# A change to a kernel

A Trainium2 kernel in raw Bass. Each change is traced through the code before it is run; then its result is given, and at the end why.

## The inputs

From the reference program:

~~~python
D_MODEL = 2048
BATCH = 1
SEQ = 256
DEPTH = 1
DEC_BATCH = 8
DEC_SEQ = 4
PAST_LEN = 2048
PAGE_SIZE = 128
RET_HEADS = 4
RET_DK = 256
RET_DV = 512
RET_CHUNK = 128
ROPE_BASE = 10000.0
RET_QK = RET_HEADS * RET_DK
RET_V = RET_HEADS * RET_DV
RWKV_HEADS = 16
RWKV_N = 64
RWKV_W = RWKV_HEADS * RWKV_N
DECAY_LORA = 64
AAA_LORA = 64
GATE_LORA = 160
SHIFT_W = 3 * RWKV_W + DECAY_LORA + AAA_LORA + GATE_LORA
D_FF = 5632
NORM_EPS = 1e-6
GN_EPS_RET = 1e-6
GN_EPS_RWKV = 64e-5
PROJ_W = 2 * RET_QK + 2 * RET_V + SHIFT_W + 2 * D_MODEL
Z_SPLITS = (RET_QK, 2 * RET_QK, 2 * RET_QK + RET_V, 2 * RET_QK + 2 * RET_V,
            2 * RET_QK + 2 * RET_V + SHIFT_W, 2 * RET_QK + 2 * RET_V + SHIFT_W + D_MODEL)
S_SPLITS = (RWKV_W, 2 * RWKV_W, 3 * RWKV_W, 3 * RWKV_W + DECAY_LORA, 3 * RWKV_W + DECAY_LORA + AAA_LORA)
kernel_name = "retention_rwkv7_gated_macaron_step"
_drawn_inputs = setup_inputs
def setup_inputs(seed: int = 0) -> dict:
    key = jax.random.key(seed)
    ks = jax.random.split(key, 32)
    f32 = jnp.float32
    L = DEPTH
    D = D_MODEL
    def nrm(k, shape, s):
        return jax.random.normal(k, shape, f32) * s
    return {
        "x_prompt": nrm(ks[0], (BATCH, SEQ, D), 1.0),
        "x_sample": nrm(ks[1], (DEC_BATCH, DEC_SEQ, D), 1.0),
        "state_ret": nrm(ks[2], (L, DEC_BATCH, RET_HEADS, RET_DK, RET_DV), 0.3),
        "state_rwkv": nrm(ks[3], (L, DEC_BATCH, RWKV_HEADS, RWKV_N, RWKV_N), 0.3),
        "state_shift": nrm(ks[4], (L, DEC_BATCH, SHIFT_W), 1.0),
        "norm_ffn1": 1.0 + nrm(ks[5], (L, D), 0.05),
        "ffn1_w_gu": nrm(ks[6], (L, D, 2 * D_FF), D ** -0.5),
        "ffn1_w_down": nrm(ks[7], (L, D_FF, D), D_FF ** -0.5),
        "norm_mix": 1.0 + nrm(ks[8], (L, D), 0.05),
        "w_in": nrm(ks[9], (L, D, PROJ_W), D ** -0.5),
        "w_ret_o": nrm(ks[10], (L, RET_V, D), RET_V ** -0.5),
        "rwkv_mu": jax.random.uniform(ks[11], (L, SHIFT_W), f32),
        "rwkv_w0": jax.random.uniform(ks[12], (L, RWKV_W), f32, -4.0, 0.0),
        "rwkv_w_up": nrm(ks[13], (L, DECAY_LORA, RWKV_W), 0.5 * DECAY_LORA ** -0.5),
        "rwkv_a0": nrm(ks[14], (L, RWKV_W), 0.5),
        "rwkv_a_up": nrm(ks[15], (L, AAA_LORA, RWKV_W), AAA_LORA ** -0.5),
        "rwkv_g_up": nrm(ks[16], (L, GATE_LORA, RWKV_W), GATE_LORA ** -0.5),
        "rwkv_k_k": 0.85 + nrm(ks[17], (L, RWKV_W), 0.05),
        "rwkv_k_a": 1.0 + nrm(ks[18], (L, RWKV_W), 0.05),
        "rwkv_r_k": nrm(ks[19], (L, RWKV_HEADS, RWKV_N), 0.1),
        "rwkv_ln_w": 1.0 + nrm(ks[20], (L, RWKV_W), 0.05),
        "rwkv_ln_b": nrm(ks[21], (L, RWKV_W), 0.01),
        "w_rwkv_o": nrm(ks[22], (L, RWKV_W, D), RWKV_W ** -0.5),
        "w_out": nrm(ks[23], (L, D, D), D ** -0.5),
        "norm_ffn2": 1.0 + nrm(ks[24], (L, D), 0.05),
        "ffn2_w_gu": nrm(ks[25], (L, D, 2 * D_FF), D ** -0.5),
        "ffn2_w_down": nrm(ks[26], (L, D_FF, D), D_FF ** -0.5),
        "norm_final": 1.0 + nrm(ks[27], (D,), 0.05),
    }
def setup_inputs(seed=0):
    import zlib
    import numpy as np
    out = dict(_drawn_inputs(seed))
    spreads = {}
    factors = {'rwkv_ln_w': 4.606, 'rwkv_ln_b': 25.687, 'norm_ffn2': 3.068}
    for name, (base, spread) in spreads.items():
        noise = np.random.default_rng([zlib.crc32(name.encode()), seed]).standard_normal(out[name].shape)
        drawn = base * np.exp(spread * noise) if base else spread * noise
        out[name] = __import__('jax').numpy.asarray(drawn.astype(out[name].dtype))
    for name, factor in factors.items():
        out[name] = (out[name] * factor).astype(out[name].dtype)
    return out
~~~

## The kernel

This version passes the check below. Parts that the changes do not touch are left out, as marked.

~~~python
from contextlib import ExitStack
import numpy as np
import concourse.bass as bass
from concourse import mybir
F32, F32R = mybir.dt.float32, mybir.dt.float32r
ALU, ACT = mybir.AluOpType, mybir.ActivationFunctionType
P = 128
D = 2048
KT = D // P
FF = 5632
HALF = FF // 2
HT = HALF // P
SEQ, SB, ST = 256, 8, 4
NS = SB * ST
T = SEQ + NS
RH, DK, DV = 4, 256, 512
VT = DV // P
RW = 1024
PAIRS = RW // P
N = 64
CH = 64
BLK = 2048
# ... lines 23 to 31 left out
C_KD = C_QD + SB * NS
C_KA0, C_KB0, C_KS, C_V1, C_V2, C_K1, C_K2 = (C_KD + n for n in (2, 4, 6, 7, 8, 9, 10))
C_FOLD = C_KD + 11
LEVELS = (2, 4, 8, 16, 32)
NB = 9
# ... lines 37 to 42 stand in the diff
PARTS = 16
LINES, APART, LOW_APART = 256, 144, 48
LOW_AT = (3, 10)
FIRST_MIX = (2, 5, 8, 11, 14)
RET_PE = ("turned", "scores", "cross0", "kv_s00", "kv_s01", "o_prompt", "kv0", "kv1", "cross1", "kv_s10", "kv_s11", "o_turned",
          "norm")
# ... lines 49 to 62 left out
RET_GAPS = (("turned", 2.0), ("scores", 3.2), ("kv_s0", 0.8), ("kv_s1", 2.2), ("kv_s2", 2.2), ("kv1", 6.9),
            ("kv_s3", 0.8), ("kv_s4", 2.1), ("kv_s5", 1.3), ("o_turned", 1.7), ("summed", 1.4), ("norm", 0.6))
# ... lines 65 to 80 left out
def build(nc, d):
    with ExitStack() as ctx:
# ... lines 83 to 89 left out
        def sem(name):
            return ctx.enter_context(nc.semaphore(name))
        psum = ctx.enter_context(nc.psum_tensor("psum", [P, 8, 512], F32))
# ... lines 93 to 112 left out
        mean_w = sb("mean_w", [P, P])
# ... lines 114 to 117 left out
        g_hi, g_lo = halves_of("g", HT)
        gate = sb("gate", [P, 2, T])
        prod = sb("prod", [P, 2, T])
        sq = sb("sq", [P, 2, T])
        sum_sq = sb("sum_sq", [P, 2, T])
        scale = sb("scale", [P, T])
# ... lines 124 to 131 left out
        mix = place[0]
# ... lines 133 to 257 left out
        used = sem("used")
# ... lines 259 to 264 left out
        x_made, gained, gained_lo = sem("x_made"), sem("gained"), sem("gained_lo")
# ... lines 266 to 269 left out
        squares, mean_made, root_made = sem("squares"), sem("mean_made"), sem("root_made")
        normed, normed_hi, normed_lo = sem("normed"), sem("normed_hi"), sem("normed_lo")
# ... lines 272 to 289 left out
        gate_back = [sem("gate_back0"), sem("gate_back1")]
        s_landed = [sem(f"s_landed{i}") for i in range(SLOTS)]
        s_sent = [sem(f"s_sent{i}") for i in range(SLOTS)]
        s_new = sem("s_new")
        rp_sent = sem("rp_sent")
# ... lines 295 to 300 stand in the diff
        def is_first(i):
            return isinstance(i, int) and i == 0
        def wait(eng, s, value):
            if not (isinstance(value, int) and value <= 0):
                eng.wait_ge(s, value)
        def loop(eng, count, body):
            body(0)
            if count > 1:
                with eng.Fori(1, count) as i:
                    body(i)
        class Chain:
            def __init__(self, eng, s):
                self.eng, self.s, self.n, self.base = eng, s, 0, 0
            def do(self, ins, wait=True):
                ins.then_inc(self.s, 1)
                self.n += 1
                if wait:
                    self.eng.wait_ge(self.s, self.base + self.n)
            def loop(self, count, body, per=None):
                before = self.n
                body(0)
                per, start = self.n - before if per is None else per, self.n
                if count > 1:
                    with self.eng.Fori(1, count) as i:
                        self.base = (i - 1) * per
                        body(i)
                        assert self.n - start == per, (self.n - start, per)
                    self.base, self.n = 0, start + per * (count - 1)
        taken = [0, 0]
        def phase(nb, npairs, times):
            b, g = taken
            taken[0] += nb * times
            taken[1] += npairs * times
            return b, g
        ffn = []
        for n in range(2):
# ... lines 337 to 343 left out
            ffn.append([(phase(4, 2, HT // 2), phase(8, 2, 4)) for _ in range(2)])
        next_ph = (mix_ph[0] + MIX_BLOCKS, mix_ph[1] + MIX_PAIRS)
        DOWN = HT * P // 2
# ... lines 347 to 374 left out
        def _(sp):
            def load(n, first, src, cols=BLK):
                wait(sp, lo_made, n * 2 + 2 * (first - 1))
                sp.dma_start(raw[:, first % 2, 0:cols], src).then_inc(raw_landed[first % 2], 16)
            def run(ph, times, src, widths, begun=0):
# ... lines 380 to 383 left out
                loop(sp, times, body)
            def feed(n, gu, down):
                for f in range(2):
                    run(ffn[n][f][0], HT // 2, gu[f], [BLK] * 4, 2 if n == f == 0 else 0)
                    run(ffn[n][f][1], 4, down[f], [DOWN] * 8)
            def load_x(n):
                sp.dma_start(x[:, 4 * n:4 * n + 4, :], d["x"][:, 4 * n:4 * n + 4, :]).then_inc(x_landed[n], 16)
            sp.dma_start(gains[:], d["gains"]).then_inc(gains_landed, 16)
            load_x(0)
            first = d["gu1"][0, 0, 0]
            sp.dma_start(raw[:, 0, 0:BLK // 2], first[:, 0:BLK // 2]).then_inc(half_landed, 16)
            sp.dma_start(raw[:, 0, BLK // 2:], first[:, BLK // 2:]).then_inc(raw_landed[0], 16)
# ... lines 396 to 400 left out
            run(lora_ph, 1, d["w_lora"], [BLK, BLK])
            run(mix_ph, RH, d["w_mix"], [BLK] * MIX_BLOCKS)
            def store_gate(j):
                sp.wait_ge(gate_z_made, j + 1)
                sp.dma_start(d["gates"][j // PAIRS, j % PAIRS // 2, j % 2], gate_z[:, j % 2, :, :]).then_inc(gate_z_sent[j % 2], 16)
            for n in range(GATE_BLOCKS):
                load(0, gates_ph[0] + n, d["w_gates"][n])
                if n >= 5 and n % 2:
                    store_gate((n - 5) // 2)
            for j in range(2):
                load(0, ret_o_ph[0] + j, d["w_ro"][0, j])
                store_gate(GATE_PAIRS - 2 + j)
            for j in range(2, 4):
                load(0, ret_o_ph[0] + j, d["w_ro"][0, j])
            mixing_over(sp)
            def load_gate(i, j, n):
                wait(sp, gate_used, i * 2 + (n * PAIRS + j - 1))
                sp.dma_start(gate_m[:, j, :, :], d["gates"][n, i, j]).then_inc(gate_back[j], 16)
            def ret_o(i):
                for j in range(4):
                    if not is_first(i):
                        load(i * 4, ret_o_ph[0] + j, d["w_ro"][i, j])
                    if j % 2 == 0:
                        load_gate(i, j // 2, 0)
            loop(sp, PAIRS // 2, ret_o)
            def rw_o(i):
                for j in range(2):
                    load(i * 2, rw_o_ph[0] + j, d["w_wo"][i, j])
                    load_gate(i, j, 1)
# ... lines 430 to 437 stand in the diff
        def _(pe):
            def products(out, wh, wl, xh, xl, start, stop):
# ... lines 440 to 446 stand in the diff
                u = 0
                for jj in range(j, j + nblk):
                    pe.wait_ge(lo_made, i * (2 * bs) + (2 * (b0 + jj) + (1 if halves else 2)))
                    slot = (b0 + jj) % 2
                    col = 0
                    for n in range(per):
                        if halves and n == per // 2:
# ... lines 454 to 460 stand in the diff
                        mm = products(psum[0:w, 2 * ((g0 + g) % 2) + m, 0:T],
                                      w_hi[:, slot, col:col + w], w_lo[:, slot, col:col + w],
                                      hi[:, k, :], lo[:, k, :], k == 0, k == nk - 1)
                        col += w
                        u += 1
                    mm.then_inc(used, 1)
            def norm(r):
                pe.wait_ge(squares, max(2 * r, 1))
                for k in range(2):
                    mm = pe.matmul(psum[:, 4, 0:T], mean_w[:, :], sum_sq[:, k, :], start=(k == 0), stop=(r == 0 and k == 1))
                if r:
                    pe.wait_ge(squares, 2 * r + 1)
                    for k in range(2):
                        mm = pe.matmul(psum[:, 4, 0:T], mean_w[:, :], sq[:, k, :], start=False, stop=(k == 1))
                mm.then_inc(mean_made, 1)
# ... lines 476 to 480 left out
            def mean(r):
                def run():
                    if r == 0:
                        pe.wait_ge(loaded, 16 * LOADS)
                    norm(r)
                return run
            def break_in():
                for k in range(1):
                    pe.matmul(psum[:, 4, 0:T], mean_w[:, :], sum_sq[:, k, :], start=(k == 0), stop=(k == 0))
            def feed(n):
                for f in range(2):
                    up_ph, down_ph = (*ffn[n][f][0], 4, 2), (*ffn[n][f][1], 8, 2)
                    def up(i):
                        enter = is_first(i) and f == 0
                        second = isinstance(i, int) and i == 1 and (n, f) != (1, 0)
                        pair(i, up_ph, 0, 0, 2, KT, h_hi, h_lo, ready=gained_by(2 * n) if enter else None, halves=is_first(i) and (f == 1 or n == 0))
                        pair(i, up_ph, 2, 1, 2, KT, h_hi, h_lo, between=break_in if second else mean(2 * n) if enter else None,
                             unit=8 if n or second else 16)
                    up(0)
                    up(1)
# ... lines 501 to 511 stand in the diff
                bank = 2 * ((lora_ph[1] + 1) % 2)
                pe.wait_ge(psum_free[(lora_ph[1] + 1) % 2], (lora_ph[1] + 1) // 2)
                pe.wait_ge(lora_gained, 1)
                for n in range(KT // 4):
# ... lines 516 to 521 left out
            def projections(i):
                for n in range(MIX_BLOCKS):
                    for q in range(PARTS):
# ... lines 525 to 530 left out
                        hi, lo = (xg_hi, xg_lo) if n < 6 else (h_hi, h_lo)
                        piece(i, (*mix_ph, MIX_BLOCKS, MIX_PAIRS), n, q, hi, lo)
            def piece(i, ph, n, q, hi=h_hi, lo=h_lo):
                b0, g0, bs, gs = ph
# ... lines 535 to 542 left out
                for u in range(16 // PARTS * q, 16 // PARTS * (q + 1)):
                    k, m = (u, 0) if single else divmod(16 * (n % 2) + u, 2)
                    mm = products(psum[:, 2 * (g % 2) + m, 0:T], w_hi[:, slot, u * P:(u + 1) * P],
                                  w_lo[:, slot, u * P:(u + 1) * P], hi[:, k, :], lo[:, k, :], k == 0, k == KT - 1)
                if q == PARTS - 1:
                    mm.then_inc(used, 1)
            def transpose(out, in_, n=P):
                return pe.transpose(out, in_, ident[0:n, 0:n])
            def retention(h, weave):
# ... lines 552 to 581 left out
                def cross(half, bank):
                    for e in range(2):
                        for pr in range(2):
                            pe.wait_ge(s_landed[2 * e + pr], h * (16 * SB // SLOTS) + 16 * (half + 1))
# ... lines 586 to 601 left out
                pe.sem_inc(parted, 1)
# ... lines 603 to 605 left out
                pe.sem_inc(parted, 1)
# ... lines 607 to 629 left out
                pe.sem_inc(parted, 1)
# ... lines 631 to 633 left out
                pe.sem_inc(parted, 1)
# ... lines 635 to 645 left out
            halves = (slice(0, 64), slice(64, P))
# ... lines 647 to 650 left out
            def rwkv(i, weave):
# ... lines 652 to 655 left out
                def mixed(q):
# ... lines 657 to 694 left out
                    pe.sem_inc(parted, 1)
# ... lines 696 to 710 left out
                    pe.sem_inc(parted, 1)
# ... lines 712 to 721 left out
                pe.sem_inc(parted, 1)
# ... lines 723 to 742 left out
                for s in LEVELS:
# ... lines 744 to 747 left out
                    pe.sem_inc(parted, 1)
# ... lines 749 to 758 left out
                    pe.sem_inc(parted, 1)
# ... lines 760 to 771 left out
                pe.sem_inc(parted, 1)
# ... lines 773 to 795 left out
                for c in range(4):
# ... lines 797 to 800 left out
                    else:
# ... lines 802 to 804 left out
                        pe.sem_inc(parted, 1)
# ... lines 806 to 816 left out
                    pe.sem_inc(parted, 1)
# ... lines 818 to 843 left out
                pe.sem_inc(parted, 1)
# ... lines 845 to 853 left out
                pe.sem_inc(parted, 1)
# ... lines 855 to 870 left out
                pe.sem_inc(parted, 1)
                for c in range(1, 4):
                    for q in range(2):
                        for v in halves:
                            cols = slice(c * CH, (c + 1) * CH)
# ... lines 876 to 901 left out
            def ret_o(i):
                for j in range(2):
                    pair(i, (*ret_o_ph, 4, 2), 2 * j, j, 2, KT, or_hi, or_lo,
                         ready=(lambda k: (o_lo, k + 1)) if is_first(i) and j == 0 else None)
            loop(pe, PAIRS // 2, ret_o)
            def rw_o(i):
                for j in range(2):
                    pair(i, (*rw_o_ph, 2, 2), j, j, 1, PAIRS, ow_hi, ow_lo,
                         ready=(lambda k: (o_lo, RH * VT + k + 1)) if is_first(i) and j == 0 else None)
            loop(pe, PAIRS // 2, rw_o)
            def out(i):
                for j in range(2):
                    pair(i, (*w_out_ph, 4, 2), 2 * j, j, 2, KT, m_hi, m_lo,
# ... lines 915 to 921 stand in the diff
            def split(n, first, cols=BLK):
                slot = first % 2
                act.wait_ge(raw_landed[slot], n * 8 + 16 * (first // 2 + 1))
                wait(act, used, n + (first - 1))
                act.activation(w_hi[:, slot, 0:cols], raw[:, slot, 0:cols], ACT.Copy).then_inc(hi_made, 2)
            def split_parts(n, first):
                slot = first % 2
                act.wait_ge(raw_landed[slot], n * 8 + 16 * (first // 2 + 1))
                wait(act, used, n + (first - 1))
                for half in range(2):
                    c = slice(half * BLK // 2, (half + 1) * BLK // 2)
# ... lines 933 to 935 left out
            def root(r):
                act.wait_ge(mean_made, r + 1)
                act.activation(scale[:, :], psum[:, 4, 0:T], ACT.Sqrt, bias=eps_c[:, 0:1]).then_inc(root_made, 1)
            def gain(r, k):
                hi = (h_hi, xg_hi, h_hi, x)[r]
                act.activation(hi[:, k, :], x[:, k, :], ACT.Copy, scale=gains[:, r, k:k + 1]).then_inc(gained, 1)
            def gain_taken(r, n):
                act.wait_ge(x_made, (r - 1) * (KT // 2) + n + 1)
                for k in range(2 * n, 2 * n + 2):
                    gain(r, k)
            def split_half(first, half):
                c = slice(half * BLK // 2, (half + 1) * BLK // 2)
# ... lines 948 to 958 left out
            for n in range(4):
                act.wait_ge(x_landed[n], 16)
                for k in range(4 * n, 4 * n + 4):
                    gain(0, k)
# ... lines 963 to 965 left out
            def feed(n):
                for f in range(2):
# ... lines 968 to 970 left out
                    def hidden_part(i):
                        act.wait_ge(hidden, i + (done + 1))
                        act.activation(g_hi[:, bass.ds(i * 2, 2), :], prod[:, :, :], ACT.Copy).then_inc(hidden_hi, 1)
                    def up(i):
# ... lines 975 to 993 left out
                        act.activation(gate[:, :, :], gate[:, :, :], ACT.Silu).then_inc(gate_made, 1)
# ... lines 995 to 1001 left out
                    def down(i):
                        for j in range(8):
                            if j > 1 or not is_first(i):
                                split(i * 8, bd + j, DOWN)
                            if f and j == 1 and i:
                                gain_taken(2 * n + 1, 2 * i - 1)
                            if f and j == 5:
                                gain_taken(2 * n + 1, 2 * i)
# ... lines 1010 to 1021 left out
            for k in range(KT):
                act.wait_ge(normed, k + 1)
# ... lines 1024 to 1045 left out
            def read_out(i, ph, j):
# ... lines 1047 to 1049 left out
                act.wait_ge(used, i * MIX_BLOCKS + (b + last_block(j) + 1))
# ... lines 1051 to 1069 left out
            def gates_piece(n, q):
# ... lines 1071 to 1073 left out
                if q == PARTS - 1 and n % 2 == 1:
# ... lines 1075 to 1077 left out
                    act.wait_ge(used, b + n + 1)
# ... lines 1079 to 1082 left out
                    act.sem_inc(psum_free[(g + j) % 2], 1)
            def retention(h, weave):
# ... lines 1085 to 1091 left out
                for tt in range(2):
                    ins = act.activation(k_tok[:, tt, :], psum[:, 4, tt * 256:(tt + 1) * 256], ACT.Copy,
                                         scale=rc[:, C_KD + tt:C_KD + tt + 1])
# ... lines 1095 to 1105 left out
                def send(bb):
                    act.wait_ge(s_new, h * SB + bb + 1)
                    act.sem_inc(parted, 1)
# ... lines 1109 to 1150 left out
            def rwkv(i, weave, final=False):
# ... lines 1152 to 1155 left out
                def mixed(q):
# ... lines 1157 to 1167 left out
                    ch.do(act.activation(decays[:, 0, :], csum[:, 0, :], ACT.Exp, scale=-KAPPA), wait=False)
                    ch.do(act.activation(decays[:, 1, :], csum[:, 0, :], ACT.Exp, scale=KAPPA), wait=False)
# ... lines 1170 to 1185 left out
                    if not q:
                        ch.do(act.activation(xm[:, :, :], eye[:, :].unsqueeze(1).broadcast_to([P, NB, CH]), ACT.Copy), wait=False)
# ... lines 1188 to 1262 left out
            loop(act, PAIRS // 2, ret_o)
# ... lines 1264 to 1271 left out
            for i in range(4):
                for j in range(4):
                    if i or j >= 2:
                        split(i * 4, w_out_ph[0] + j)
                    if j == 1 and i:
                        gain_taken(2, 2 * i - 1)
                    if j == 3:
                        gain_taken(2, 2 * i)
            split(0, ffn[1][0][0][0])
            root_begins()
            split(0, ffn[1][0][0][0] + 1)
# ... lines 1283 to 1290 stand in the diff
            do = ch.do
            def split_half(n, first, half):
                slot, c = first % 2, slice(half * BLK // 2, (half + 1) * BLK // 2)
                dve.wait_ge(hi_made, n * 2 + (2 * first + half + 1))
                dve.tensor_tensor(w_lo[:, slot, c], raw[:, slot, c], w_hi[:, slot, c].bitcast(F32), ALU.subtract).then_inc(lo_made, 1)
# ... lines 1296 to 1300 left out
            def inverse_root(r):
                dve.wait_ge(root_made, r + 1)
                do(dve.reciprocal(scale[:, :], scale[:, :]))
            def gain_low(r, k):
                hi, lo = ((h_hi, h_lo), (xg_hi, xg_lo), (h_hi, h_lo))[r]
                dve.wait_ge(gained, r * KT + k + 1)
                dve.scalar_tensor_tensor(out=lo[:, k, :], in0=x[:, k, :], scalar=gains[:, r, k:k + 1],
                                         in1=hi[:, k, :].bitcast(F32), op0=ALU.mult, op1=ALU.subtract).then_inc(gained_lo, 1)
            do(dve.memset(eps_c[:, 0:1], EPS), wait=False)
            do(dve.memset(eps_c[:, 1:2], GN_EPS))
            dve.sem_inc(eps_made, 1)
            dve.memset(prod[:, :, :], 0.0).then_inc(idle_made, 1)
            def squared(pr):
                do(dve.tensor_tensor(sq[:, :, :], x[:, pr, :], x[:, pr, :], ALU.mult))
# ... lines 1315 to 1322 left out
            def add_first_squares(pairs):
                for k in pairs:
                    dve.wait_ge(first_squares, k + 1)
                    to = first_sq[:, 0:2, :] if k == 1 else sum_sq[:, :, :]
                    do(dve.tensor_tensor(sum_sq[:, :, :], to, first_sq[:, 2 * k:2 * k + 2, :], ALU.add))
            def feed(n):
                for f in range(2):
                    (b, g), (bd, gd) = ffn[n][f]
                    done = (2 * n + f) * (HT // 2)
                    gates = done
                    def product(i):
                        dve.wait_ge(used, i * 4 + (b + 4))
                        wait(dve, hidden_lo, i + done)
                        s = 2 * ((g + 1) % 2)
                        dve.tensor_tensor(prod[:, :, :], psum[:, s:s + 2, 0:T], twice(scale), ALU.mult).then_inc(up_scaled, 1)
                        dve.wait_ge(up_scaled, i + (done + 1))
                        dve.sem_inc(psum_free[(g + 1) % 2], 1)
                        dve.wait_ge(gate_made, i + (gates + 1))
                        dve.tensor_tensor(prod[:, :, :], prod[:, :, :], gate[:, :, :], ALU.mult).then_inc(hidden, 1)
                    def scale_gate(i):
                        dve.wait_ge(used, i * 4 + (b + 2))
                        wait(dve, hidden, i + done)
                        s = 2 * (g % 2)
                        dve.tensor_tensor(gate[:, :, :], psum[:, s:s + 2, 0:T], twice(scale), ALU.mult).then_inc(gate_scaled, 1)
                        dve.wait_ge(gate_scaled, i + (gates + 1))
                        dve.sem_inc(psum_free[g % 2], 1)
                    def low(i):
                        dve.wait_ge(hidden_hi, i + (done + 1))
                        pr = bass.ds(i * 2, 2)
                        dve.tensor_tensor(g_lo[:, pr, :], prod[:, :, :], g_hi[:, pr, :].bitcast(F32),
                                          ALU.subtract).then_inc(hidden_lo, 1)
                    def up(i):
# ... lines 1355 to 1366 left out
                        if is_first(i) and f == 0:
                            if n == 0:
                                add_first_squares(range(1, 8))
                                dve.sem_inc(squares, 1)
                            split(i * 4, b + 3)
                            inverse_root(2 * n)
# ... lines 1373 to 1376 left out
                    loop(dve, HT // 2, up)
                    split(0, bd, DOWN)
                    product(HT // 2 - 1)
                    split(0, bd + 1, DOWN)
                    low(HT // 2 - 1)
                    if f == 0:
                        add(4, 8, bd, gd, DOWN, 0.5, following=ffn[n][1][0][0])
                    else:
                        add(4, 8, bd, gd, DOWN, 0.5, 2 * n + 1, None if n else lora_ph[0])
            def twice(v):
                return v[:, :].unsqueeze(1).broadcast_to([P, 2, T])
            def add(times, per, b, g, cols, factor, r=None, following=None):
                def take(i, j):
                    dve.wait_ge(used, i * per + (b + (j + 1) * per // 2))
# ... lines 1391 to 1393 left out
                    pr = bass.ds(i * 4 + 2 * j, 2)
                    do(dve.scalar_tensor_tensor(out=x[:, pr, :], in0=psum[:, s:s + 2, 0:T], scalar=factor, in1=x[:, pr, :],
                                                op0=ALU.mult, op1=ALU.add))
                    dve.sem_inc(psum_free[(g + j) % 2], 1)
                    if r is None:
                        return
                    if r < 3:
                        dve.sem_inc(x_made, 1)
                def take_squares(i, j):
                    if r is None:
                        return
                    squared(bass.ds(i * 4 + 2 * j, 2))
                    if r == 3:
                        dve.sem_inc(x_made, 1)
                    if (i, j) == (times - 1, 1):
# ... lines 1409 to 1415 stand in the diff
                        for k in range(2 * n, 2 * n + 2):
                            gain_low(r, k)
                def body(i):
                    for j in range(per):
                        if j > 1 or not is_first(i):
                            split(i * per, b + j, cols)
# ... lines 1422 to 1426 left out
                        if j == per // 2:
                            take(i, 0)
                        if j == per // 2 + 1:
                            take_squares(i, 0)
                            low_of(2 * i)
                if r is None:
                    ch.loop(times, body, 2)
                else:
                    do(dve.memset(sum_sq[:, :, :], 0.0))
                    for i in range(times):
                        body(i)
# ... lines 1438 to 1443 stand in the diff
                    for half in range(2):
                        split_half(0, following + 1, half)
                    low_of(2 * times - 1)
            feed(0)
            b, g = lora_ph
            inverse_root(1)
            def samples(v):
                return v.rearrange("p (b t) -> p b t", t=ST + 1)
            def shift(out, tmp, z, mu):
# ... lines 1453 to 1456 left out
                do(dve.scalar_tensor_tensor(out=out[:, 0:SEQ], in0=tmp[:, 0:SEQ], scalar=mu, in1=z[:, 1:1 + SEQ],
                                            op0=ALU.mult, op1=ALU.add), wait=False)
                do(dve.scalar_tensor_tensor(out=oq, in0=tq, scalar=mu, in1=zq[:, :, 1:], op0=ALU.mult, op1=ALU.add))
            def z_scaled(dst, tiles, g, w=P, bank=None):
                s = 2 * (g % 2) if bank is None else bank
                do(dve.tensor_tensor(dst[0:w, 0:tiles, 1:1 + SEQ], psum[0:w, s:s + tiles, 0:SEQ],
                                     scale[0:w, 0:SEQ].unsqueeze(1).broadcast_to([w, tiles, SEQ]), ALU.mult), wait=False)
                per_token = scale[0:w, SEQ:T].rearrange("p (b t) -> p b t", t=ST)
# ... lines 1465 to 1468 left out
                if bank is None:
                    dve.sem_inc(psum_free[g % 2], 1)
# ... lines 1471 to 1479 left out
            def z_main(j):
                dve.wait_ge(used, mix_ph[0] + last_block(j) + 1)
                z_scaled(zs[:, j], 2, mix_ph[1] + j)
            def tile(k):
                dve.scalar_tensor_tensor(out=prod[:, k % 2, :], in0=x[:, k, :], scalar=gains[:, 1, k:k + 1], in1=scale[:, :],
                                         op0=ALU.mult, op1=ALU.mult).then_inc(normed, 1)
            dve.wait_ge(lora_landed, 16)
            dve.tensor_tensor(lora_w[:, :, :], lora_w[:, :, :], gains[:, 1, :].unsqueeze(2).broadcast_to([P, KT, GATE1]),
                              ALU.mult).then_inc(lora_gained, 1)
            tile(0)
            for k in range(KT):
# ... lines 1491 to 1498 left out
                if k == 2:
                    do(dve.memset(zs[:, :, :, 0:1], 0.0), wait=False)
                    do(dve.memset(last[:, :, :], 0.0), wait=False)
                    dve.wait_ge(used, b + 2)
                    z_scaled(zs[:, 1], 2, g)
                elif k == 7:
                    dve.wait_ge(strips_made, 1)
                    do(dve.tensor_copy(rot[:, 0, :], psum[:, 2 * ((g + 1) % 2), 0:T]))
                    dve.sem_inc(psum_free[(g + 1) % 2], 1)
                    dve.sem_inc(strips_out, 1)
# ... lines 1509 to 1516 left out
            dve.sem_inc(lora_shifted, 1)
            dve.sem_inc(last_made, 1)
# ... lines 1519 to 1534 left out
            def rotate(i, ph, j):
                b, g = ph
                dve.wait_ge(used, i * MIX_BLOCKS + (b + last_block(j) + 1))
                s = 2 * ((g + j) % 2)
                factor = 1.0 if j == 3 else DK ** -0.5
                def times(n, bank, t):
# ... lines 1541 to 1547 left out
                dve.sem_inc(psum_free[(g + j) % 2], 1)
# ... lines 1549 to 1563 left out
            def shifts_end(i):
# ... lines 1565 to 1570 left out
                dve.sem_inc(zs_used, 1)
                dve.sem_inc(last_made, 1)
# ... lines 1573 to 1580 left out
            def retention(h, weave):
# ... lines 1582 to 1609 left out
                def states(half, e):
                    after(ret_pe, RET_PE, f"kv_s{half}{e}")
                    for pr in range(2):
                        u = 2 * e + pr
                        dve.scalar_tensor_tensor(out=s_ret[:, u, :, :], in0=s_ret[:, u, :, :], scalar=rc[:, C_KS:C_KS + 1],
                                                 in1=psum[:, 4 + 2 * pr:6 + 2 * pr, :], op0=ALU.mult, op1=ALU.add).then_inc(s_new, 1)
# ... lines 1616 to 1640 left out
            def retention_end(h):
                dve.wait_ge(ret_act, at(RET_ACT, "root", h))
                do(dve.reciprocal(r_scale[:, :], r_scale[:, :]))
                dve.tensor_tensor(o_ret[:, bass.ds(h * VT, VT), :], o_T[:, :, :],
                                  r_scale[:, :].unsqueeze(1).broadcast_to([P, VT, T]), ALU.mult).then_inc(ret_dve, 1)
# ... lines 1646 to 1650 left out
            def rwkv(i, weave, final=False):
# ... lines 1652 to 1657 left out
                def mixed(q):
# ... lines 1659 to 1662 left out
                    do(dve.tensor_scalar(c(C_OKA), c(C_KA), -1.0, 1.0, ALU.mult, ALU.add), wait=False)
# ... lines 1664 to 1720 left out
                do(dve.tensor_tensor(xt[:, 0, :], lm[:, 0, :], eye[:, :], ALU.add), wait=False)
# ... lines 1722 to 1783 left out
                do(dve.tensor_tensor(ysb[:, :, SEQ:T], psum[:, 6:8, 256:256 + NS], us[:, :, 1, :], ALU.add), wait=False)
# ... lines 1785 to 1806 left out
                for q in range(2):
                    do(dve.scalar_tensor_tensor(out=yc[:, q, :], in0=yc[:, q, :], scalar=pp2[:, q, C_LNB:C_LNB + 1],
                                                in1=bonus[:, q, :], op0=ALU.add, op1=ALU.add), wait=(q == 1))
# ... lines 1810 to 1834 left out
            def product(i, j, n):
                b, g, per = (*ret_o_ph, 2) if n == 0 else (*rw_o_ph, 1)
                s = 2 * ((g + j) % 2)
                dve.wait_ge(used, i * (2 * per) + (b + (j + 1) * per))
                dve.wait_ge(gate_back[j], i * 16 + 16 * (n * PAIRS // 2 + 1))
                pr = bass.ds(i * 4 + 2 * j, 2)
                if n == 0:
                    ins = dve.tensor_tensor(part[:, pr, :], psum[:, s:s + 2, 0:T], gate_m[:, j, :, :], ALU.mult)
# ... lines 1843 to 1847 left out
                dve.sem_inc(psum_free[(g + j) % 2], 1)
                if n:
                    dve.tensor_tensor(prod_m[:, :, :], prod_m[:, :, :], part[:, pr, :], ALU.add).then_inc(merged, 1)
            def merged_rest(i, j):
                pr = bass.ds(i * 4 + 2 * j, 2)
                dve.wait_ge(merged_hi, i * 2 + (j + 1))
                dve.tensor_tensor(m_lo[:, pr, :], prod_m[:, :, :], m_hi[:, pr, :].bitcast(F32), ALU.subtract).then_inc(merged_lo, 1)
# ... lines 1855 to 1868 left out
            loop(dve, PAIRS // 2, ret_o)
            split(0, rw_o_ph[0])
            product(PAIRS // 2 - 1, 1, 0)
            split(0, rw_o_ph[0] + 1)
            for n in range(PAIRS):
                product(n // 2, n % 2, 1)
                split(0, rw_o_ph[0] + n + 2)
# ... lines 1876 to 1886 stand in the diff
                pool.dma_start(dst[:], d[src]).then_inc(loaded, 16)
            pool.wait_ge(used, lora_ph[0])
            pool.dma_start(lora_w[:], d["w_lora2"]).then_inc(lora_landed, 16)
            for dst, src in ((head_raw, "head_w"), (lpk, "lpk"), (trig, "trig"), (levels_m, "levels_m"), (tri, "tri"), (tri_s, "tri_s"), (eye, "eye"),
                             (own, "own"), (run_m, "run_m"), (fold3, "fold3")):
# ... lines 1892 to 1898 left out
            pool.wait_ge(used, mix_ph[0] + 6)
            mixed_in(pool, 0, 3)
            def move(dst, src, done):
                pool.sem_inc(parted, 1)
# ... lines 1903 to 1915 left out
            def mix_step(i, final=False):
# ... lines 1917 to 1931 left out
                for n, s in enumerate((1,) + LEVELS):
# ... lines 1933 to 1939 left out
                    pool.tensor_tensor(lm[:, t:NB, :], mp[:, t:NB, 0, :],
                                       levels_m[:, n, :].unsqueeze(1).broadcast_to([P, NB - t, CH]), ALU.mult).then_inc(rw_pool, 1)
                    if s == 4:
                        pool.tensor_tensor(v_own[:, :, :], tok_s[:, 3, :].unsqueeze(1).broadcast_to([P, SB, N]),
                                           own[:, :].unsqueeze(2).broadcast_to([P, SB, N]), ALU.mult).then_inc(rw_pool, 1)
# ... lines 1945 to 1948 left out
                pool.tensor_tensor(u_own[:, :, :], um_s[:, :].unsqueeze(1).broadcast_to([P, SB, N]),
                                   own[:, :].unsqueeze(2).broadcast_to([P, SB, N]), ALU.mult).then_inc(rw_pool, 1)
# ... lines 1951 to 1971 left out
            mixing_over(pool)
            pool.wait_ge(spilled, 16)
            for k in range(KT // 2):
                pool.wait_ge(used, w_out_ph[0] + 2 * k - 2)
# ... lines 1976 to 1981 stand in the diff
    j, i = np.meshgrid(i, i, indexing="ij")
    jc, ic = j[:, :CH] % CH, i[:, :CH]
    tri = np.stack([jc < ic, jc <= ic], 1)
    lev = np.stack([(jc // (2 * s) == ic // (2 * s)) & (jc % (2 * s) < s) & (ic % (2 * s) >= s)
# ... lines 1986 to 1995 left out
    for h in range(RH):
# ... lines 1997 to 2005 left out
        rc[h, :, C_QD:C_KD] = (of * np.exp(lg * (np.arange(NS) % ST + 1))).reshape(-1)
# ... lines 2007 to 2016 left out
    return {k: np.ascontiguousarray(v, dtype=f) for k, v in dict(
        mean_w=np.full((P, P), 1.0 / D), head_w=(j // N == i // N) / N, ident=np.eye(P),
        tri=tri, levels_m=lev, tri_s=np.stack([one & (jc < ic), one & (jc <= ic)], 1), eye=jc == ic,
        own=np.arange(P)[:, None] % NS // ST == np.arange(SB)[None, :],
        fold3=np.arange(P)[:, None] % NS == np.arange(3 * NS)[None, :] % NS,
        run_m=np.tile(run, (P, 1)), trig=np.stack([np.cos(ang), np.sin(ang)], 1), rc=rc).items()}
def kernel(**inputs):
# ... lines 2024 to 2026 left out
    def columns(w, widths, blocks):
        k, m = w.shape
        u = w.reshape(k // P, P, m // widths, widths).transpose(2, 1, 0, 3)
        return u.reshape(m // widths, P, blocks, -1).transpose(0, 2, 1, 3)
    def gate_up(w):
        w = w[0].reshape(D, 2, 2, HALF)
        out = np.stack([np.concatenate([columns(w[:, n, f], 2 * P, 2) for n in range(2)], 1) for f in range(2)])
        return out
# ... lines 2035 to 2040 stand in the diff
    gr0 = l0 + 128 + 160
    gw0 = gr0 + D
    mix = []
    for h in range(RH):
        steps = [columns(w_in[:, s0 + n * RW + h * 2 * P:s0 + n * RW + (h + 1) * 2 * P], 2 * P, 2)[0] for n in range(3)]
# ... lines 2046 to 2055 left out
        mix.append(np.concatenate(steps, 0))
    w_lora = columns(w_in[:, l0:l0 + 2 * P], 2 * P, 2)[0]
    w_lora = w_lora[None]
    w_lora2 = columns(w_in[:, l0 + 2 * P:gr0], GATE1, 1).reshape(P, KT, GATE1)
    w_gates = columns(w_in[:, gr0:], 2 * P, 2).reshape(-1, P, BLK)
    w_ro = columns(a["w_ret_o"][0], 2 * P, 2).reshape(4, 4, P, BLK)
    w_wo = columns(a["w_rwkv_o"][0], 2 * P, 1).reshape(4, 2, P, BLK)
    def tiles(v):
        return np.moveaxis(v.reshape(*v.shape[:-1], -1, P), (-1, -2), (0, 1))
    x = np.concatenate([a["x_prompt"].reshape(SEQ, D), a["x_sample"].reshape(NS, D)], 0)
    pp = np.zeros((PAIRS, P, PP), np.float32)
    pp[:, 0:64, 0:P] = a["rwkv_w_up"][0].reshape(64, PAIRS, P).transpose(1, 0, 2)
    pp[:, 64:P, 0:P] = a["rwkv_a_up"][0].reshape(64, PAIRS, P).transpose(1, 0, 2)
    gup = a["rwkv_g_up"][0].reshape(160, PAIRS, P).transpose(1, 0, 2)
# ... lines 2070 to 2073 left out
    shp[:PAIRS, :, :3 * SB] = shift[:, :3 * RW].reshape(SB, 3, PAIRS, P).transpose(2, 3, 1, 0).reshape(PAIRS, P, 3 * SB)
    mu = a["rwkv_mu"][0]
    shp[:PAIRS, :, 3 * SB:] = mu[:3 * RW].reshape(3, PAIRS, P).transpose(1, 2, 0)
    shp = shp.reshape(RH + 1, 2, P, SHP).transpose(0, 2, 1, 3)
    for c, name in ((C_W0, "rwkv_w0"), (C_A0, "rwkv_a0"), (C_KK, "rwkv_k_k"), (C_KA, "rwkv_k_a"), (C_RK, "rwkv_r_k"),
                    (C_LNW, "rwkv_ln_w"), (C_LNB, "rwkv_ln_b")):
        pp[:, :, c] = a[name][0].reshape(PAIRS, P)
# ... lines 2081 to 2084 left out
        copies = 1 if k < 2 else 3
        lpk[:copies * n, k * SB:(k + 1) * SB] = np.tile(shift[:, c:c + n].T, (copies, 1))
        lpk[:copies * n, 3 * SB + k] = np.tile(mu[c:c + n], copies)
    gains = np.stack([tiles(a[n].reshape(-1)) for n in ("norm_ffn1", "norm_mix", "norm_ffn2", "norm_final")], 1)
    s_ret = a["state_ret"][0].reshape(2, 2, 2, RH, P, 2, DV).transpose(3, 2, 5, 0, 4, 1, 6).reshape(RH, SB, P, 2, DV)
# ... lines 2090 to 2096 stand in the diff
                rwkv_s=(PAIRS, P, SB, N), last_lora=(P, 3, 1 + SB), last=(RH, P, 6, 1 + SB))
    nc = bacc.Bacc("TRN2", target_bir_lowering=False, num_devices=1)
    d, arrs = {}, {}
    for name, v in arrays.items():
        v = np.ascontiguousarray(v)
# ... lines 2102 to 2110 left out
    y = o["y"].transpose(2, 1, 0).reshape(T, D)
    ret_p = o["ret_p"].transpose(0, 2, 1, 3).reshape(1, 1, RH, DK, DV)
    ret_s = o["ret_s"].reshape(RH, 2, 2, 2, P, 2, DV).transpose(3, 5, 1, 0, 4, 2, 6).reshape(1, SB, RH, DK, DV)
    rw_p = o["rwkv_p"].reshape(2 * PAIRS, N, N).transpose(0, 2, 1)[None, None]
    rw_s = o["rwkv_s"].reshape(PAIRS, 2, N, SB, N).transpose(3, 0, 1, 4, 2).reshape(1, SB, 2 * PAIRS, N, N)
    main = o["last"].reshape(RH, P, 3, 2, 1 + SB).transpose(4, 2, 0, 3, 1).reshape(1 + SB, 3 * RW)
    low = o["last_lora"].transpose(2, 1, 0).reshape(1 + SB, 3 * P)[:, :288]
    z = np.concatenate([main, low], 1)
    c = np.ascontiguousarray
    return (c(y[:SEQ].reshape(1, SEQ, D)), c(y[SEQ:].reshape(SB, ST, D)), c(ret_p), c(rw_p), c(z[None, 0:1]),
            c(ret_s), c(rw_s), c(z[None, 1:]))
~~~

## The check

Each version is built for the chip and then run in the instruction-level simulator with its race detector on. The run must end, and the outputs must be finite and agree with the reference within bounds. A version can fail by a data race, a semaphore race, a deadlock, NaN or inf, wrong values, a read of memory that it has not written, or a refusal by the build. The simulator fills memory that was never written with NaN and refuses most reads of bytes that still belong to an earlier tile.

## Change 1, to the kernel above

~~~diff
--- before.py
+++ after.py
@@ -37,6 +37,7 @@
 SLOTS = 4
 LOADS, MIX_LOADS = 2, 10
 IDLE = 10
+LAST_POOL = 2
 MIX_BLOCKS, MIX_PAIRS = 18, 10
 GATE_PAIRS = 2 * D // (2 * P)
 GATE_BLOCKS = 2 * GATE_PAIRS
@@ -295,6 +296,7 @@
         wp_sent = [sem("wp_sent0"), sem("wp_sent1")]
         ws_sent = [sem("ws_sent0"), sem("ws_sent1")]
         stored = sem("stored")
+        factor_made, factor_copied, final_pool = sem("factor_made"), sem("factor_copied"), sem("final_pool")
         parted = sem("parted")
         def at(steps, name, unit):
             return unit * len(steps) + (steps.index(name) + 1)
@@ -430,8 +432,11 @@
             loop(sp, PAIRS // 2, rw_o)
             run(w_out_ph, 4, d["w_out"], [BLK] * 4)
             feed(1, d["gu2"], d["down2"])
-            for k in range(KT // 2):
-                sp.wait_ge(normed, KT + k + 1)
+            for k in (2, 3, 4, 0, 5, 6, 1, 7):
+                if k < LAST_POOL:
+                    sp.wait_ge(final_pool, k + 1)
+                else:
+                    sp.wait_ge(normed, KT + k - LAST_POOL + 1)
                 sp.dma_start(d["y"][:, 2 * k:2 * k + 2, :], x[:, 2 * k:2 * k + 2, :]).then_inc(stored, 16)
             sp.wait_ge(stored, 16 * (KT // 2))
         @block.tensor
@@ -440,7 +445,7 @@
                 pe.matmul(out, wh, xh, start=start, stop=False)
                 pe.matmul(out, wh, xl, start=False, stop=False)
                 return pe.matmul(out, wl, xh, start=False, stop=stop)
-            def pair(i, ph, j, g, nblk, nk, hi, lo, widths=(P, P), ready=None, halves=False, between=None, unit=8):
+            def pair(i, ph, j, g, nblk, nk, hi, lo, widths=(P, P), ready=None, halves=False, between=None, unit=8, apart=False):
                 b0, g0, bs, gs = ph
                 pe.wait_ge(psum_free[(g0 + g) % 2], i * (gs // 2) + (g0 + g) // 2)
                 per = nk * len(widths) // nblk
@@ -454,7 +459,10 @@
                             pe.wait_ge(lo_made, i * (2 * bs) + 2 * (b0 + jj + 1))
                         if between is not None and u == unit:
                             between()
-                        k, m = divmod(u, len(widths))
+                        if apart:
+                            m, k = divmod(u, nk)
+                        else:
+                            k, m = divmod(u, len(widths))
                         w = widths[m]
                         if ready is not None and m == 0:
                             pe.wait_ge(*ready(k))
@@ -501,11 +509,15 @@
                     with pe.Fori(2, HT // 2) as i:
                         up(i)
                     done = (2 * n + f) * (HT // 2)
-                    def down(i):
+                    def down(i, apart=False):
                         pair(i, down_ph, 0, 0, 4, HT, g_hi, g_lo,
                              ready=(lambda k: (hidden_lo, done + k // 2 + 1)) if is_first(i) else None)
-                        pair(i, down_ph, 4, 1, 4, HT, g_hi, g_lo)
-                    loop(pe, 4, down)
+                        pair(i, down_ph, 4, 1, 4, HT, g_hi, g_lo, apart=apart)
+                    if n and f:
+                        loop(pe, 3, down)
+                        down(3, apart=True)
+                    else:
+                        loop(pe, 4, down)
             feed(0)
             pair(0, (*lora_ph, 2, 2), 0, 0, 2, KT, xg_hi, xg_lo, ready=gained_by(1), halves=True, between=mean(1))
             def last_lora():
@@ -915,7 +927,10 @@
                          ready=(lambda k: (merged_lo, k // 2 + 1)) if is_first(i) and j == 0 else None)
             loop(pe, 4, out)
             feed(1)
-            norm(3)
+            pe.wait_ge(squares, 6)
+            pe.matmul(psum[:, 4, 0:T], mean_w[:, :], sum_sq[:, 0, :], start=True, stop=False)
+            pe.wait_ge(squares, 7)
+            pe.matmul(psum[:, 4, 0:T], mean_w[:, :], sq[:, 1, :], start=False, stop=True).then_inc(mean_made, 1)
         @block.scalar
         def _(act):
             ch = Chain(act, act_chain)
@@ -1283,8 +1298,12 @@
             gain_taken(2, KT // 2 - 1)
             feed(1)
             root_begins()
-            gain_taken(3, KT // 2 - 1)
+            for k in range(KT - 2, KT):
+                act.wait_ge(x_made, KT + k - 6)
+                gain(3, k)
             root(3)
+            act.wait_ge(factor_made, 1)
+            act.activation(gate[:, 0, :], psum[:, 5, 0:T], ACT.Copy).then_inc(factor_copied, 1)
         @block.vector
         def _(dve):
             ch = Chain(dve, dve_chain)
@@ -1409,7 +1428,19 @@
                         dve.sem_inc(squares, 1)
                         return
                     do(dve.tensor_tensor(sum_sq[:, :, :], sum_sq[:, :, :], sq[:, :, :], ALU.add))
-                    if (i, j) == (times - 1, 0):
+                    if (i, j) == (times - 1, 0) and r < 3:
+                        dve.sem_inc(squares, 1)
+                def take_last():
+                    for m in range(2):
+                        k = KT - 2 + m
+                        dve.wait_ge(used, (times - 1) * per + b + per // 2 + (m + 1) * per // 4)
+                        do(dve.scalar_tensor_tensor(out=x[:, k, :], in0=psum[:, 2 * ((g + 1) % 2) + m, 0:T], scalar=factor,
+                                                    in1=x[:, k, :], op0=ALU.mult, op1=ALU.add))
+                        do(dve.tensor_tensor(sq[:, m, :], x[:, k, :], x[:, k, :], ALU.mult))
+                        dve.sem_inc(x_made, 1)
+                        if m == 0:
+                            do(dve.tensor_tensor(sum_sq[:, 0, :], sum_sq[:, 0, :], sum_sq[:, 1, :], ALU.add))
+                            do(dve.tensor_tensor(sum_sq[:, 0, :], sum_sq[:, 0, :], sq[:, 0, :], ALU.add))
                         dve.sem_inc(squares, 1)
                 def low_of(n):
                     if r is not None and r < 3:
@@ -1438,6 +1469,8 @@
                 if following is not None:
                     for half in range(2):
                         split_half(0, following, half)
+                if r == 3:
+                    return take_last()
                 take(times - 1, 1)
                 take_squares(times - 1, 1)
                 if r is not None and r < 3:
@@ -1876,11 +1909,14 @@
                 merged_rest(n // 2, n % 2)
             add(4, 4, *w_out_ph, BLK, 1.0, 2, ffn[1][0][0][0])
             feed(1)
-            inverse_root(3)
+            dve.wait_ge(root_made, 4)
+            do(dve.reciprocal(psum[:, 5, 0:T], scale[:, :]))
+            dve.sem_inc(factor_made, 1)
             dve.wait_ge(gained, 4 * KT)
-            for n in range(KT // 2):
+            for n in range(LAST_POOL, KT // 2):
                 pr = slice(2 * n, 2 * n + 2)
-                dve.tensor_tensor(x[:, pr, :], x[:, pr, :], twice(scale), ALU.mult).then_inc(normed, 1)
+                dve.tensor_tensor(x[:, pr, :], x[:, pr, :], psum[:, 5, 0:T].unsqueeze(1).broadcast_to([P, 2, T]),
+                                  ALU.mult).then_inc(normed, 1)
         @block.gpsimd
         def _(pool):
             for dst, src in ((mean_w, "mean_w"), (ident, "ident")):
@@ -1976,6 +2012,12 @@
                 if k:
                     pool.wait_ge(x_back, 16 * k)
                 pool.dma_start(x[:, 2 * k:2 * k + 2, :], d["spill"][:, 2 * k:2 * k + 2, :]).then_inc(x_back, 16)
+            pool.wait_ge(factor_copied, 1)
+            pool.wait_ge(gained, 3 * KT + 2 * LAST_POOL)
+            for n in range(LAST_POOL):
+                pr = slice(2 * n, 2 * n + 2)
+                pool.tensor_tensor(x[:, pr, :], x[:, pr, :], gate[:, 0, :].unsqueeze(1).broadcast_to([P, 2, T]),
+                                   ALU.mult).then_inc(final_pool, 1)
 def consts():
     f = np.float32
     i = np.arange(P)
@@ -2035,6 +2077,10 @@
     def down(w):
         w = w[0].reshape(2, HALF, D)
         return np.stack([columns(w[f], 2 * P, 4).reshape(4, 8, P, -1) for f in range(2)])
+    def last_apart(w, packed):
+        pair = w[0].reshape(2, HT, P, D // P, P)[1, :, :, -2:]
+        packed[1, 3, 4:8] = pair.transpose(1, 2, 0, 3).reshape(P, 4, -1).transpose(1, 0, 2)
+        return packed
     w_in = a["w_in"][0]
     q0, k0, v0, g0, s0 = 0, RH * DK, 2 * RH * DK, 2 * RH * DK + RH * DV, 2 * RH * DK + 2 * RH * DV
     l0 = s0 + 3 * RW
@@ -2090,7 +2136,7 @@
     s_rw = a["state_rwkv"][0].reshape(SB, PAIRS, 2, N, N).transpose(1, 2, 4, 0, 3).reshape(PAIRS, P, SB, N)
     arrays = dict(
         x=tiles(x), gu1=gate_up(a["ffn1_w_gu"]), gu2=gate_up(a["ffn2_w_gu"]), down1=down(a["ffn1_w_down"]),
-        down2=down(a["ffn2_w_down"]), w_lora=w_lora, w_lora2=w_lora2, w_mix=np.stack(mix), w_gates=w_gates, w_ro=w_ro, w_wo=w_wo,
+        down2=last_apart(a["ffn2_w_down"], down(a["ffn2_w_down"])), w_lora=w_lora, w_lora2=w_lora2, w_mix=np.stack(mix), w_gates=w_gates, w_ro=w_ro, w_wo=w_wo,
         w_out=columns(a["w_out"][0], 2 * P, 2).reshape(4, 4, P, BLK), gains=gains, pp=pp, shp=shp, lpk=lpk, s_ret=s_ret, s0=s_rw,
         **consts())
     outs = dict(y=(P, KT, T), ret_p=(RH, 2, P, DV), ret_s=(RH, SB, P, 2, DV), rwkv_p=(PAIRS, P, N),
~~~

### Trace

1. Hunks in order.
- `LAST_POOL = 2`; new semaphores `factor_made`, `factor_copied`, `final_pool`.
- SP: stores in order (2,3,4,0,5,6,1,7); k<2 wait `final_pool`, others `normed >= KT+k-1`.
- PE `pair`: flag `apart`, `m, k = divmod(u, nk)`; used for the last down pair of feed(1), f=1; `loop(pe, 3, down)` plus `down(3, apart=True)`.
- PE end: `norm(3)` becomes two matmuls into bank 4, on `sum_sq[:,0]` and `sq[:,1]`, waits `squares` 6 and 7.
- ACT end: waits `x_made >= KT+k-6`, `gain(3,k)` for k=14,15; copies bank 5 to `gate[:,0,:]`.
- DVE: no `squares` increment at (3,0) for r=3; `take_last`; reciprocal into bank 5; final multiplies n=2..7 read bank 5.
- Pool: multiplies pairs 0 and 1 by `gate[:,0,:]`.
- Host: `last_apart` repacks `down2[1,3,4:8]`.

2. PE order under `apart`. nk=22, nblk=4, per=11. u=0..21 gives m=0, k=0..21 (blocks b+4, b+5); u=22..43 gives m=1 (blocks b+6, b+7). Each m writes its own bank, start at k=0, stop at k=21. `down(3)` with Python i=3 gives the wait values the old Fori trip i=3 gave; `is_first(3)` is false. Increments of `used` per block are unchanged.

3. Host packing. `w[0].reshape(2,22,128,16,128)[1,:,:,-2:]` has shape (k,p,m,c). Transposing (1,2,0,3) gives (p,m,k,c), 5632 columns, cut into 4 blocks of 1408 = DOWN. Block 0: m0, k0..10; block 1: m0, k11..21; blocks 2, 3: m1. This matches step 2, and blocks 4:8 of i=3 are output tiles 14, 15. `packed` comes from `np.stack`, so it is writable.

4. `take_last` waits on `used`. times=4, per=8: m=0 waits 24+b+4+2 = b+30, m=1 waits `(2*8)//4`=4, so b+32. Blocks of i=3, pair 1 are b+28..b+31; after b+29 `used` is b+30, so bank s holds tile 14 complete. DVE reads bank s while PE writes bank s+1, a different bank. Was the final `psum_free` increment, now dropped, needed? No printed PE `pair` follows, and the end matmuls use bank 4. Lines 1391 to 1393 of `take` are left out, so any further wait skipped with them cannot be listed.

5. `x_made`. r=1 and r=2 give 8 each, 16 in all. For r=3, `take_squares` increments at (0,0)..(3,0), 7 times, giving 23; `take_last` gives 24 and 25. ACT waits 16+14-6=24 and 25. Each increment follows `do` on the x update and on `sq[:,m]`, so DVE has finished reading `x[:,k]` before ACT scales it in place. In ACT's `down`, `gain_taken(3,n)` waits 16+n+1 for n=0..6, up to 23: met.

6. `squares`. r=0 gives 1, r=1 gives 2 and 3, r=2 gives 4 and 5. For r=3 the (3,0) increment is skipped, and (3,1) is never called, since `take_last` returns first. `take_last` increments once per m: 6 after the folds, 7 after `sq[:,1]`. At 6, `sum_sq[:,0]` holds both lanes of pairs 0..6 plus tile 14; at 7, `sq[:,1]` holds tile 15. All 16 tiles are summed once. During m=1 DVE writes only `x[:,15]` and `sq[:,1]`, not `sum_sq`, so PE's first matmul reads settled bytes. The write of `sq[:,0]` follows the chained add of (3,0).

7. DVE chain count. For r=3 `add` unrolls in Python, so the extra `do` calls are counted statically with base 0. `following` is None for n=1, and the skipped `low_of` is empty for r=3.

8. Reciprocal into bank 5. It waits `root_made >= 4`, and ACT's `root(3)` wrote `scale`. The output is fp32, legal for a VectorE PSUM write. Earlier users of bank 5 were in the mixing phase; DVE has since waited on `used` counts from far later matmuls, and ACT's earlier reads lie behind several ACT increments that DVE waited on. `do` waits for completion, then `dve.sem_inc(factor_made, 1)` fires.

9. Who reads bank 5 afterwards? ACT: `act.wait_ge(factor_made, 1)`, then `act.activation(gate[:, 0, :], psum[:, 5, 0:T], ACT.Copy)`. DVE: `dve.wait_ge(gained, 4 * KT)`, then six `tensor_tensor` ops reading `psum[:, 5, 0:T]`, all 128 partitions. Does anything separate them? `gained` reaches 64 with `gain(3,15)`, which ACT issues before `root(3)`, so the wait is long met when the reciprocal ends. DVE never waits on `factor_copied`; only Pool does. ACT's copy waits on no `normed` value. Both engines are released by the same event and read one bank, all four quadrants, together. The Trainium skill, PSUM — Partial Sum Buffer, states that two engines on one bank × quadrant collide, a ScalarE read against a VectorE read included, with wrong data for the readers, and that PSUM is to be guarded by bank. This pair is unordered on every schedule. The Trainium skill does not say whether the simulator's detector reports a read against a read.

10. Legality. The DVE multiply takes one PSUM input (stride-0 broadcast) and one SBUF input, within the one-PSUM-input rule. Pool reads `x` and `gate` in SBUF only, fp32, both from partition 0.

11. `gate[:,0,:]` overwrite. Its last reader is DVE's `product(10)` multiply, which DVE sees complete through `hidden_hi` in `low(10)` (ACT waits `hidden` first); `factor_made` comes later. ACT's own Silu on `gate` precedes `gate_made`, which DVE waited on. Ordered.

12. Pool multiplies. `gained >= 48+4 = 52` covers gains of tiles 0..3, in ACT queue order. `factor_copied` is attached to the copy itself. The two Pool ops write disjoint slices, each core on its own partitions. DVE's reads of tiles 0..3 finished before `x_made` 17 and 18. `final_pool` reaches 1, then 2.

13. Stores. `normed` is 16 after the `tile` calls; n=2 gives 17, n=7 gives 22. SP: k=2 waits 16+2-2+1=17, k=7 waits 22; k=0 waits `final_pool` 1, k=1 waits 2. Eight DMAs give `stored` 128. No cycle: Pool depends on ACT, ACT on DVE's `factor_made`, which stands behind no wait on Pool's final multiplies.

14. Weighing. Counts, packing and values close in steps 2 to 8 and 11 to 13. One fault remains: step 9, ACT's copy and DVE's first multiply reading bank 5 with no semaphore between them, released together by the reciprocal. The doubt is whether the detector flags two reads; if not, the outputs would be right. The forecast is a PSUM bank conflict.

Verdict before the run: it fails with a data race (chance of passing: 42 in 100).

### Result

The version failed with a data race.

~~~text
PsumBankConflict: PSUM bank conflict (core 0): DVE READ(psum) and the earlier Activation READ(psum) both use PSUM bank 5, partitions 0-31, and nothing orders them: the earlier instruction is Activation instruction #1108 and engine DVE is only synchronized with Activation instructions through #1107.
Prior Instruction I-18092 : ACT Activation wait:S[factor_made]>=1 out=[dt.float32@sb_gate_61_set:[[576, 128], [1, 288]]] in=[dt.float32@psum_set+2560:[[4096, 128], [1, 288]], 0, 1, 0] func=ActivationFunctionType.Copy  update:S[factor_copied]++1
Current Instruction I-21240 : DVE TensorTensor wait:S[gained]>=64 out=[dt.float32@sb_x_59_set+1152:[[4608, 128], [1, 576]]] in=[dt.float32@sb_x_59_set+1152:[[4608, 128], [1, 576]], dt.float32@psum_set+2560:[[4096, 128], [0, 2], [1, 288]]] op=AluOpType.mult  update:S[normed]++1
~~~

## Trying a fix

Step 9 found it: ACT's factor copy, released by `factor_made`, and DVE's first final multiply, released by `gained>=64`, both read bank 5. The repair is to make DVE wait for `factor_copied`. That single wait covers all six multiplies and leaves Pool's share intact.

~~~diff
--- before.py
+++ after.py
@@ -1914,4 +1914,5 @@
             dve.sem_inc(factor_made, 1)
             dve.wait_ge(gained, 4 * KT)
+            dve.wait_ge(factor_copied, 1)
             for n in range(LAST_POOL, KT // 2):
                 pr = slice(2 * n, 2 * n + 2)
~~~

The increment of `factor_copied` sits on ACT's copy itself, so DVE's reads of bank 5 start after that read has completed. No cycle arises: the copy needs only `factor_made`, raised before the new wait, and `factor_copied` is never reset, so Pool's wait still holds. The remaining risk is a later fault hidden by this stop, in Pool's multiplies, the reordered stores or the values. Steps 2 to 8 and 11 to 13 account for these, so the risk is small. Chance of passing: 92 in 100.

The patched version passed the check.

The run confirms that the added wait cures the fault: ACT's read of bank 5 ends before DVE's multiplies begin (simulator only, not run on a chip). It gives up the overlap of the copy with the first multiply; Pool's share stays. One phrase is loose to the point of error: the multiply is not "released by `gained>=64`". That count is met by `gain(3, 15)`, before `root(3)`; the end of the reciprocal frees the multiply.

## Why change 1 failed

The rule comes from the Trainium skill, PSUM — Partial Sum Buffer: two engines that access one bank × quadrant at the same time collide, reads against reads included, so readers on different engines need an order among themselves. Before the change the factor stayed in `scale` in SBUF, and the final multiplies read `twice(scale)` there.

A chip would likely be harmed too (not run): by that page, overlapping readers raise the collision error and mostly receive wrong data.

The trace in hindsight. Step 9 decided it, and it holds. The result settles the doubt of steps 9 and 14: the detector reports a read against a read in one bank. Step 4 rested on left-out lines of `take`; step 8 rested on left-out mixing-phase code for the earlier users of bank 5. The patched version keeps `take_last`, the `apart` order, the host packing and the reciprocal into bank 5, so those parts pass the simulator's check together.

To carry over. When a change makes more than one engine read the same PSUM bank × quadrant, the same bytes or not, check that semaphores order the readers against each other, not only against the writer; two engines reading one bank × quadrant at the same time collide.
